# A change to a kernel

A Trainium2 kernel in raw Bass. Each change is traced through the code before it is run; then its result is given, and at the end why.

## The inputs

From the reference program:

~~~python
D_MODEL = 1024
BATCH = 1
SEQ = 1024
DEPTH = 1
HEAD_DIM = 64
D_ATTN = D_MODEL // 2
D_RWKV = D_MODEL - D_ATTN
N_Q_HEADS = D_ATTN // HEAD_DIM
N_KV_HEADS = max(1, N_Q_HEADS // 4)
Q_PER_KV = N_Q_HEADS // N_KV_HEADS
D_KV = N_KV_HEADS * HEAD_DIM
WINDOW = 128
BLOCK = 128
N_BUCKETS = 32
MAX_DISTANCE = 128
N_RWKV_HEADS = D_RWKV // HEAD_DIM
LORA_DECAY = 64
LORA_ICLR = 64
LORA_GATE = 128
RWKV_COLS = 3 * D_RWKV + LORA_DECAY + LORA_ICLR + LORA_GATE
RWKV_SPLITS = (D_RWKV, 2 * D_RWKV, 3 * D_RWKV, 3 * D_RWKV + LORA_DECAY, 3 * D_RWKV + LORA_DECAY + LORA_ICLR)
D_IN = D_ATTN + 2 * D_KV + RWKV_COLS
D_FF = 4 * D_MODEL
CONV_WIDTH = 3
NORM_EPS = 1e-6
GN_EPS = 64e-5
NEG_INF = -1e30
CHUNK = 64
D_MIX = D_MODEL
GLA_W = D_MIX // 2
GLA_HEADS = 4
GLA_DV = GLA_W // GLA_HEADS
GLA_DK = GLA_DV // 2
GLA_QK_W = GLA_HEADS * GLA_DK
GLA_GATE_RANK = 16
GLA_GATE_TAU = 16.0
HGRN_W = D_MIX // 4
HGRN_HEADS = 4
HGRN_DV = HGRN_W // HGRN_HEADS
HGRN_DK = 64
SB_HEADS = 4
def setup_inputs(seed=0):
    out = dict(first_inputs(seed))
    for name, value in second_inputs(seed + 1).items():
        if name != "x":
            out[name + "_2"] = value
    return out
def setup_inputs(seed=0):
    import zlib
    import numpy as np
    out = dict(_drawn_inputs(seed))
    spreads = {}
    factors = {'norm_mix_post': 3.331,
     'norm_ffn_pre': 3.561,
     'norm_ffn_post': 43.399,
     'sinks': 26.303,
     'ln_x_g': 3.662,
     'ln_x_b': 3.699,
     'conv_b': 3.426,
     'b_ada_2': 5.946,
     'w_gla_gate2_2': 3.281,
     'b_gla_gate_2': 8.0,
     'gla_norm_w_2': 72.068,
     'hgrn_norm_w_2': 96.241}
    for name, (base, spread) in spreads.items():
        noise = np.random.default_rng([zlib.crc32(name.encode()), seed]).standard_normal(out[name].shape)
        drawn = base * np.exp(spread * noise) if base else spread * noise
        out[name] = __import__('jax').numpy.asarray(drawn.astype(out[name].dtype))
    for name, factor in factors.items():
        out[name] = (out[name] * factor).astype(out[name].dtype)
    return out
~~~

## The kernel

This version passes the check below. Parts that the changes do not touch are left out, as marked.

~~~python
from contextlib import ExitStack, contextmanager
import numpy as np
import concourse.bass as bass
from concourse import mybir
ACT = mybir.ActivationFunctionType
ALU = mybir.AluOpType
F32 = mybir.dt.float32
F32R = mybir.dt.float32r
U32 = mybir.dt.uint32
AX_X = mybir.AxisListType.X
P = 128
T = 1024
D = 1024
KT = D // P
NB = T // P
RC = 64
# ... lines 17 to 20 left out
SCALE = 64 ** -0.5
N_BUCKETS, MAX_DISTANCE = 32, 128
G_IN, G_OUT, G_FFN = 0, 20, 28
FFN_GROUPS, GROUP = 4, 8
G_IN2 = G_FFN + FFN_GROUPS * 3 * GROUP
N_GATE2, N_CHAN2, N_TOK2 = 8, 13, 8
G_OUT2 = G_IN2 + N_GATE2 + N_CHAN2 + N_TOK2
# ... lines 28 to 43 left out
        self.eng, self.busy = eng, False
# ... lines 45 to 49 left out
    def wait_ge(self, sem, value):
        self.settle()
        self.eng.wait_ge(sem, value)
# ... lines 53 to 64 left out
def build(nc, dr, stop=99):
    with ExitStack() as ctx:
        sems = {}
        def S(name):
            if name not in sems:
                sems[name] = ctx.enter_context(nc.semaphore(name))
            return sems[name]
        def at(name, shape, unit, dt=F32, off=0):
            return nc.alloc_sbuf_tensor_at(name, shape, dt, offset=BASE + int(unit * UNIT) + off)
# ... lines 74 to 76 left out
        x_hi = at("x_hi", [P, KT, T], 6, F32R)
# ... lines 78 to 83 left out
        def par(name, a=0, n=None, p0=0, p1=P):
            c, w = COL[name]
            return cst[p0:p1, c + a:c + a + (w - a if n is None else n)]
# ... lines 87 to 99 left out
        proj = at("proj", [P, 20, T], 22)
# ... lines 101 to 105 left out
        bias = at("bias", [P, 8, 256], 47)
# ... lines 107 to 138 left out
        o1 = proj[:, 6:10, :]
        rk2 = at("rk2", [P, 4, T], 18)
        oc = at("oc", [P, 2, T], 42)
# ... lines 142 to 147 left out
        gv = at("gv", [P, T], 48)
        x2 = at("x2", [P, KT, T], 22)
        proj2 = at("proj2", [P, N_CHAN2, T], 22)
# ... lines 151 to 156 stand in the diff
        g5 = at("g5", [P, 2, T], 14)
        lbt = at("lbt", [P, 2, T], 16)
        pl = Places((10, 22), (43, 49))
        e7 = pl("e7", [P, 2, 7, 4, P])
        s_m = pl("s_m", [P, 2, 8, P])
        zz = pl("zz", [P, 2, 4, P])
# ... lines 163 to 168 left out
        gmask = pl("gmask", [P, 8, P])
# ... lines 170 to 179 left out
        hn_r = at("hn_r", [P, 96], 45, off=512)
        gate_in = at("gate_in", [P, 2, T], 46)
        y2 = at("y2", [P, KT, T], 22)
        x3 = at("x3", [P, KT, T], 30)
        ps = ctx.enter_context(nc.psum_tensor("ps", [P, 8, 512], F32))
        def pair(b):
            return ps[:, b:b + 2, :].rearrange("p a b -> p (a b)")
        def rs_of(n):
            return pair(4 + 2 * (n % 2))
        sm = {}
        for name, w in (("eps", 1), ("silu_c", 8), ("ada", 24), ("omka", 4), ("kn", 64), ("kinv", 64),
                        ("mx", 8), ("nm", 8), ("es", 8), ("den", 8), ("rec", 8), ("lb_d", 2), ("lb_e", 2), ("lb", 2), ("omlb", 2), ("ecl", 8), ("one", 1), ("took", 1), ("took_v", 1)):
# ... lines 192 to 197 left out
        gate_dram = nc.dram_tensor("gate_spill", (8, P, T), F32).ap()
        sq_of = {0: sq_a, 1: sq_a, 2: sq_a, 3: sq_b, 4: sq_b, 5: sq_a}
        pairs_a, pairs_b, pairs_c = (at(f"pairs_{u}", [P, 2, T], u) for u in (30, 38, 34))
# ... lines 201 to 206 stand in the diff
        @block.sync
        def _(sp):
            def load(g, u):
# ... lines 210 to 212 left out
            with sp.Fori(1, N_TILES // 2) as i:
                for u in range(2):
                    g = sp.snap(2 * i + u)
                    src = dr["wall"][bass.ds(g, 1)]
                    sp.wait_ge(S("w_split"), 2 * i + u - 1)
                    load(src, u).then_inc(S(f"w_in{u}"), 16)
# ... lines 219 to 222 left out
        def _(pool):
            def split(g, u, turn, first=False):
# ... lines 225 to 227 left out
                nc.gpsimd.tensor_tensor(w_hi[:, u, :, :], w_raw[:, u, :, :],
                                        sm["one"].unsqueeze(2).to_broadcast([P, KT, P]), ALU.mult).then_inc(S("w_hi_done"), 1)
                pool.wait_ge(S("w_hi_done"), g + 1)
                nc.gpsimd.tensor_tensor(w_lo[:, u, :, :], w_raw[:, u, :, :], w_hi[:, u, :, :].bitcast(F32),
                                        ALU.subtract).then_inc(S("w_split"), 1)
# ... lines 233 to 242 left out
            def exponents(b, s, first=False):
# ... lines 244 to 249 left out
                for l in range(7):
# ... lines 251 to 253 left out
                    tt(e[:, :, 0:hw], ref, c_[:, :, 0:hw], ALU.subtract).then_inc(S("d_done"), 1)
                    tt(e[:, :, hw:], c_[:, :, hw:], ref, ALU.subtract).then_inc(S("d_done"), 1)
# ... lines 256 to 268 left out
        def _(pe):
# ... lines 270 to 387 left out
            def spread(src, m, b0):
                for t in range(NB):
                    for h in range(2):
                        c = (m * NB + t) * 2 + h
                        last = mm(ps[64 * h:64 * h + 64, b0 + t // 4, (t % 4) * P:(t % 4 + 1) * P],
                                  src[:, c:c + 1].to_broadcast([P, 64]), par("ident"), start=True, stop=True)
                return last
# ... lines 395 to 406 left out
            with pe.Fori(0, 8) as i:
# ... lines 408 to 444 left out
                for s in range(2):
# ... lines 446 to 465 left out
                    for m, q in H2:
                        o = ps[q, 7, m * 64:m * 64 + 64]
                        mm(o, st[q, s, m, :], ar[q, s, m, 1, :], start=True, stop=False)
                        mm(o, u_sb[q, m, :], m1[q, s, m, 64:], start=False, stop=False)
# ... lines 470 to 482 stand in the diff
                              par("mean_half"), start=True, stop=True)
                last.then_inc(S("gn_mm"), 1)
            pe.wait_ge(S("gn_rstd"), 1)
            pe.wait_ge(S("oc_done"), 4)
# ... lines 487 to 498 stand in the diff
            gemm(G_OUT, 0, x_hi, x_lo, parts=("x_lo_done", 8))
            gemm(G_OUT + 1, 1, x_hi, x_lo)
            with pe.Fori(G_OUT // 2 + 1, G_FFN // 2) as i:
                for u in range(2):
                    gemm(2 * i + u, u, x_hi, x_lo)
            norm_sum(1)
            norm_sum(2)
            with pe.Fori(0, FFN_GROUPS) as gr:
                with pe.Fori(0, GROUP) as j:
                    g = pe.snap(G_FFN + 3 * GROUP * gr + 2 * j)
                    for u in range(2):
                        gemm(g + u, u, x_hi, x_lo, parts=None if u else ("x_lo_done", 16))
# ... lines 511 to 518 left out
            gemm(G_IN2, 0, x_hi, x_lo, parts=("x_lo_done", 24))
            gemm(G_IN2 + 1, 1, x_hi, x_lo)
            with pe.Fori(G_IN2 // 2 + 1, (G_IN2 + N_GATE2 + N_CHAN2 - 1) // 2) as i:
                for u in range(2):
                    gemm(2 * i + u, u, x_hi, x_lo)
# ... lines 524 to 529 stand in the diff
                    pe.wait_ge(S("turn_cp"), n)
# ... lines 531 to 536 stand in the diff
            with pe.Fori(1, N_TOK2 // 2 - 1) as i:
                for u in range(2):
                    gemm(2 * i + (g0 + 1 + u), (g0 + 1 + u) % 2, x_hi, x_lo)
                    turn2(2 * i + u, u)
# ... lines 541 to 552 stand in the diff
            def gla_block(b, s, last=False):
                if not last:
                    pe.wait_ge(S("kh_done"), b + 1)
                    pe.wait_ge(S("khT_cp"), b + 1)
                    for m in range(4):
                        i_ = nc.tensor.transpose(ps[:, 6, m * P:(m + 1) * P], kh[:, m, :], par("ident"))
                    i_.then_inc(S("khT_mm"), 1)
                for l in range(8):
                    if l < 7:
                        pe.wait_ge(S("z_done"), 7 * b + l + 1)
                    pe.wait_ge(S("lev_cp"), 8 * b + l + 1)
                    n = P // 2 if l < 7 else P
# ... lines 565 to 575 stand in the diff
                        pe.wait_ge(S("st2_upd"), b + 1)
                        for h in range(4):
                            q = slice(64 * (h % 2), 64 * (h % 2) + 64)
                            mm(ps[q, 7, (h // 2) * P:(h // 2 + 1) * P], kh[:, h // 2, q], v_b[:, s, h, :],
                               start=True, stop=True)
                            i_ = mm(ps[q, 7, 256 + (h // 2) * 64:256 + (h // 2) * 64 + 64], kh[:, 2 + h // 2, q],
                                    v_b[:, s, 4 + h // 2, q], start=True, stop=True)
                        i_.then_inc(S("ds2_mm"), 1)
# ... lines 584 to 591 left out
                for h in range(4):
# ... lines 593 to 595 left out
                    i_ = mm(o, st2[q, 256 + (h // 2) * 64:256 + (h // 2) * 64 + 64], qe[q, s, 2 + h // 2, :],
                            start=False, stop=True)
                i_.then_inc(S("o2_mm"), 1)
# ... lines 599 to 646 left out
            for k in range(6):
                pe.wait_ge(S("hn_sq"), k + 1)
                for t in range(NB):
                    last = mm(ps[:, 0, (k * NB + t) * 2:(k * NB + t) * 2 + 2], sq_h[:, k % 2, t * P:(t + 1) * P],
                              par("mean2") if k < 4 else par("mean_half"), start=True, stop=True)
                last.then_inc(S("hn_mm"), 1)
            pe.wait_ge(S("hn_rstd"), 1)
            for k in range(6):
                if k >= 2:
                    pe.wait_ge(S("hn_out"), k - 1)
                spread(hn_r, k, 2 + 2 * (k % 2)).then_inc(S("hn_bc"), 1)
            if stop <= 5:
                return
            g0 = G_OUT2
            gemm(g0, g0 % 2, x_hi, x_lo, parts=("x_lo_done", 32))
            gemm(g0 + 1, (g0 + 1) % 2, x_hi, x_lo)
            with pe.Fori(1, 4) as i:
                for u in range(2):
                    gemm(2 * i + (g0 + u), (g0 + u) % 2, x_hi, x_lo)
            norm_sum(5)
        @block.scalar
        def _(eng):
            act = InOrder(eng)
            fn = act.op(nc.scalar.activation)
            def copy(out, in_):
                return fn(out, in_, ACT.Copy)
# ... lines 673 to 675 left out
            def norm(n, src, ready):
                for k in range(KT):
# ... lines 678 to 680 left out
                    fn(sq_of[n][:, k % 2, :], src(k), ACT.Square).then_inc(S("norm_sq"), 1)
                act.wait_ge(S("norm_mm"), 4 * n + 4)
                fn(rs_of(n), rs_of(n), ACT.Sqrt, bias=sm["eps"]).then_inc(S("norm_root"), 1)
            def high(n, src, sem):
                for k in range(KT):
                    if sem:
                        act.wait_ge(S(sem), 8 * n + k + 1)
                    copy(x_hi[:, k, :], src(k)).then_inc(S("x_hi_done"), 1)
# ... lines 689 to 699 left out
            fn(sm["silu_c"], par("c"), ACT.Silu).then_inc(S("c_silu"), 1)
            norm(0, lambda k: x_in[:, k, :], lambda k: act.wait_ge(S(f"x_in{k // 4}"), 16))
            act.wait_ge(S("bias_mm"), 1)
            copy(bias_row[0:8, :], ps[0:8, 0, 0:384]).then_inc(S("bias_cp"), 1)
            act.wait_ge(S("bias_cp"), 1)
            act.dma_start(bias_dram, bias_row[0:8, :].unsqueeze(1).to_broadcast([8, P, 384])).then_inc(S("bias_out"), 16)
# ... lines 706 to 711 left out
            for g in range(6):
# ... lines 713 to 715 left out
                copy(proj[:, g, :] if g < 5 else raw[:, 1, :], pair(2 * (g % 2))).then_inc(S("gemm_evac"), 1)
            act.wait_ge(S("turn_mm"), 1)
            copy(proj[:, 5, :], pair(4)).then_inc(S("turn_cp"), 1)
            for g in (6, 7):
                act.wait_ge(S("gemm_mm"), g + 1)
                copy(raw[:, g % 2, :], pair(2 * (g % 2))).then_inc(S("gemm_evac"), 1)
# ... lines 722 to 774 left out
            def key_squares(m):
# ... lines 776 to 778 left out
                fn(tt_[:, m % 2, :], kkn[:, m, :], ACT.Square).then_inc(S("kn_sq"), 1)
            def rates(m):
# ... lines 781 to 784 left out
                fn(kka[:, m, :], pair(2), ACT.Sigmoid, bias=par("a0", m, 1)).then_inc(S("lora_sig"), 1)
# ... lines 786 to 788 left out
            fn(proj[:, 19, :], proj[:, 19, :], ACT.Sigmoid).then_inc(S("lora_act"), 1)
# ... lines 790 to 793 left out
            fn(sm["kn"], ps[:, 4, 0:64], ACT.Sqrt).then_inc(S("kn_sqrt"), 1)
# ... lines 795 to 802 left out
            def prepare(c, s):
# ... lines 804 to 806 left out
                copy(v_ch[:, s, :, :], proj[:, 14:18, t]).then_inc(S("ch_exp"), 1)
            def chunk_pair(i, last=False):
# ... lines 809 to 812 left out
                for l in range(5):
                    for s in range(2):
                        act.wait_ge(S(f"y_mm{s}"), 5 * i + l + 1)
                        copy(y_sb[:, s, :, :], ps[:, 4 * s, 0:256]).then_inc(S(f"y_cp{s}"), 1)
                for s in range(2):
                    c = 2 * i + s
                    act.wait_ge(S("rhs_mm"), c + 1)
                    copy(rhs[:, :, :], ps[:, 6, 0:256]).then_inc(S("rhs_cp"), 1)
# ... lines 821 to 824 left out
                    copy(o1[:, :, bass.ds(c * RC, RC)], ps[:, 7, 0:256].rearrange("p (m t) -> p m t", t=RC))\
# ... lines 826 to 832 left out
            with act.Fori(0, 7) as i:
                chunk_pair(i)
# ... lines 835 to 840 stand in the diff
                    act.wait_ge(S("gn_mm"), m - 1)
                fn(osq[:, m % 2, :], pair(2 * (m % 2)), ACT.Square).then_inc(S("gn_sq"), 1)
            act.wait_ge(S("gn_var"), 1)
# ... lines 844 to 851 stand in the diff
            def y1_tile(k):
                g = G_OUT + k
                act.wait_ge(S("gemm_mm"), g + 1)
                copy(y1[:, k, :], pair(2 * (g % 2))).then_inc(S("gemm_evac"), 1)
# ... lines 856 to 860 left out
            eng.preload_act_table_set("gelu_apprx_tanh_and_others")
            with act.Fori(0, FFN_GROUPS) as gr:
                with act.Fori(0, GROUP) as j:
                    p = act.snap(GROUP * gr + j)
                    g = act.snap(G_FFN + 3 * GROUP * gr + 2 * j)
                    for u, dst in enumerate((cg, cv)):
# ... lines 867 to 869 left out
                        fn(dst[:, :], pair(2 * u), ACT.Identity, bias=par("conv_b")[:, bass.ds(col, 1)],
                           scale=par("conv_w")[:, bass.ds(128 + col, 1)]).then_inc(S("conv_a"), 1)
                    act.wait_ge(S("gemm_evac"), g + 1)
                    fn(cg[:, :], cg[:, :], ACT.Gelu_apprx_tanh).then_inc(S("gelu"), 1)
                    act.wait_ge(S("prod"), p + 2)
                    copy(f_hi[:, bass.ds(j, 1), :], gv[:, :].unsqueeze(1)).then_inc(S("f_hi_done"), 1)
            act.wait_ge(S("gemm_mm"), G_IN2)
            act.dma_start(x2[:, :, :], x1_dram.rearrange("p (k t) -> p k t", t=T)).then_inc(S("x1_back"), 16)
            act.wait_ge(S("gemm_evac"), G_IN2)
# ... lines 879 to 885 left out
            for k in range(N_GATE2):
                g = G_IN2 + k
                if k >= 2:
                    act.wait_ge(S(f"gate_out{k % 2}"), 16 * (k // 2))
                act.wait_ge(S("gemm_mm"), g + 1)
                fn(gate_st[:, k % 2, :], pair(2 * (g % 2)), ACT.Silu).then_inc(S("gemm_evac"), 1)
                act.wait_ge(S("gemm_evac"), g + 1)
                act.dma_start(gate_dram[k], gate_st[:, k % 2, :]).then_inc(S(f"gate_out{k % 2}"), 16)
            for k in range(N_CHAN2):
                g = G_IN2 + N_GATE2 + k
                act.wait_ge(S("gemm_mm"), g + 1)
                if k in (0, 1, 9, 10):
                    i_ = fn(proj2[:, k, :], pair(2 * (g % 2)), ACT.Copy, scale=SCALE)
# ... lines 899 to 904 stand in the diff
            for k in range(N_TOK2):
                g = G_IN2 + N_GATE2 + N_CHAN2 + k
                act.wait_ge(S("gemm_mm"), g + 1)
# ... lines 908 to 933 stand in the diff
                        .then_inc(S("lbt_ln"), 1)
                    act.wait_ge(S("fb_read"), m - 1)
                    fn(src, src, ACT.Sigmoid, scale=-1.0).then_inc(S("kb_sig"), 1)
            act.wait_ge(S("lsig"), 4)
            act.dma_start(gmask[:, :, :], dr["gmask"].rearrange("p (l t) -> p l t", t=P)).then_inc(S("gmask_in"), 16)
            act.sem_inc(S("khT_cp"), 1)
            act.sem_inc(S("o2_cp"), 1)
            act.wait_ge(S("kb_done"), 2)
            def stage(b, s):
                t = bass.ds(b * P, P)
                copy(c_b[:, s, :, :], c4[:, :, t])
                copy(k_b[:, s, :, :], proj2[:, 4:8, t])
                copy(q_b[:, s, :, :], proj2[:, 0:4, t])
                copy(v_b[:, s, :, :], v2[:, 0:6, :, :].rearrange("p j t c -> p j (t c)")[:, :, t]).then_inc(S("blk_stage"), 1)
            def exponentials(b, s, early=False):
                act.wait_ge(S("d_done"), 15 * b + 1)
                fn(e_end[:, :, :], e_end[:, :, :], ACT.Exp)
                fn(qe[:, s, :, :], c_b[:, s, :, :], ACT.Exp).then_inc(S("e_done"), 1)
                for l in range(7):
                    act.wait_ge(S("d_done"), 15 * b + 2 * l + 3)
                    fn(e7[:, s, l, :, :], e7[:, s, l, :, :], ACT.Exp).then_inc(S("e_done"), 1)
                if not early:
                    act.wait_ge(S("st2_upd"), b)
                fn(sm["ecl"][:, 4 * s:4 * s + 4].unsqueeze(2), c_b[:, s, :, P - 1:P], ACT.Exp).then_inc(S("ecl_done"), 1)
            def gla_block(b, s, first=False, last=False):
                if not last:
                    stage(b + 1, 1 - s)
                    act.wait_ge(S("khT_mm"), b + 1)
                    copy(kh[:, :, :], ps[:, 6, :].rearrange("p (m c) -> p m c", c=P)).then_inc(S("khT_cp"), 1)
# ... lines 963 to 965 left out
                for h in range(2):
# ... lines 967 to 969 left out
                    i_ = copy(proj2[q, 4:6, t], ps[q, 4 + h, 256:].rearrange("p (m t) -> p m t", t=P))
                i_.then_inc(S("o2_cp"), 1)
# ... lines 972 to 983 left out
            def soft(n):
# ... lines 985 to 992 left out
                fn(a, a, ACT.Ln, bias=1.0).then_inc(S("sb_ln"), 1)
            def take_out(h):
                act.wait_ge(S("sb_pv"), NB * (h + 1))
                q = slice(64 * (h % 2), 64 * (h % 2) + 64)
                copy(proj2[q, 9 + h // 2, :], pair(4 + 2 * (h // 2))[q, :]).then_inc(S("oc2_cp"), 1)
            soft(0)
            soft(1)
            for n, (h, b) in enumerate(steps):
# ... lines 1001 to 1003 left out
                fn(wts[:, n % 2, b * P:], pair(2 * (n % 2))[:, b * P:], ACT.Exp).then_inc(S("sb_w"), 1)
# ... lines 1005 to 1009 left out
            for k in range(6):
# ... lines 1011 to 1013 left out
                    act.wait_ge(S("o2_cp"), 9)
                fn(sq_h[:, k % 2, :], proj2[:, k, :], ACT.Square).then_inc(S("hn_sq"), 1)
# ... lines 1016 to 1028 stand in the diff
            act.dma_start(x3[:, :, :], x2_dram.rearrange("p (k t) -> p k t", t=T)).then_inc(S("x2_back"), 16)
            def y2_tile(k):
                g = G_OUT2 + k
                act.wait_ge(S("gemm_mm"), g + 1)
                copy(y2[:, k, :], pair(2 * (g % 2))).then_inc(S("gemm_evac"), 1)
# ... lines 1034 to 1040 left out
        def _(eng):
            dve = InOrder(eng)
            tt, ts, stt = (dve.op(f) for f in (nc.vector.tensor_tensor, nc.vector.tensor_scalar,
                                               nc.vector.scalar_tensor_tensor))
            vcopy, memset, reciprocal, scan, reduce_max, copy_pred = (dve.op(f) for f in (
# ... lines 1046 to 1050 left out
            def norm_pair(n, j):
# ... lines 1052 to 1054 left out
                tt(pairs_of[n][:, j % 2, :], sq_of[n][:, 0, :], sq_of[n][:, 1, :], ALU.add).then_inc(S("norm_pair"), 1)
# ... lines 1056 to 1058 left out
            def low(n, k, src):
                dve.wait_ge(S("x_hi_done"), 8 * n + k + 1)
                tt(x_lo[:, k, :], src, x_hi[:, k, :].bitcast(F32), ALU.subtract).then_inc(S("x_lo_done"), 1)
            def apply(n, k, buf, src, gain, shift=None):
                i_ = stt(buf[:, k % 2, :], src(k), gain(k), rs_of(n), ALU.mult, ALU.mult)
                if shift is not None:
                    i_ = ts(buf[:, k % 2, :], buf[:, k % 2, :], shift(k), None, ALU.add)
                i_.then_inc(S("h_done"), 1)
# ... lines 1067 to 1073 left out
            def modulation(n):
# ... lines 1075 to 1077 left out
                if k == 0:
                    i_ = ts(acc, w, sm["silu_c"][:, 0:1], None, ALU.mult)
                else:
                    i_ = stt(acc, w, sm["silu_c"][:, k:k + 1], acc, ALU.mult, ALU.add)
                i_.then_inc(S("ada_acc"), 1)
# ... lines 1083 to 1090 left out
            ts(sm["ada"][:, 8:16], sm["ada"][:, 8:16], 1.0, None, ALU.add).then_inc(S("ada_done"), 1)
# ... lines 1092 to 1109 left out
            def attend(b, s, first=False):
                k0 = P if first else 0
                n = 2 * P - k0
                for g in range(2):
# ... lines 1114 to 1117 left out
                    for x in range(2):
                        i_ = stt(sc[:, g, 2 * x:2 * x + 2, k0:],
# ... lines 1120 to 1167 left out
            def prepare(c, s):
# ... lines 1169 to 1173 left out
                tt(k_ch[:, s, :, :], proj[:, 10:14, t], e_pos[:, s, :, :], ALU.mult).then_inc(S("ch_prep"), 1)
# ... lines 1175 to 1190 left out
            def chunk_pair(i, last=False):
# ... lines 1192 to 1203 left out
                for s in range(2):
# ... lines 1205 to 1211 left out
                    tt(st[:, 1 - s, :, :], st[:, s, :, :], ps[:, 6, 0:256].rearrange("p (m c) -> p m c", c=RC),
                          ALU.add)
                    tt(st[:, 1 - s, :, :], st[:, 1 - s, :, :], e_neg[:, s, :, RC:].to_broadcast([P, 4, RC]),
                       ALU.mult).then_inc(S("st_upd"), 1)
                if not last:
                    prepare(2 * i + 3, 1)
            for s in range(2):
                prepare(s, s)
# ... lines 1220 to 1225 stand in the diff
            dve.wait_ge(S("gn_mm"), 4)
            ts(sm["kn"], ps[:, 4, 0:64], GN_EPS, None, ALU.add)
            reciprocal(sm["kn"], sm["kn"]).then_inc(S("gn_var"), 1)
# ... lines 1229 to 1242 stand in the diff
            dve.wait_ge(S("x_again"), 16)
            for k in range(KT):
                stt(nrm_a[:, k % 2, :], y1[:, k, :], par("g_mix_post", k, 1), rs_of(1), ALU.mult, ALU.mult)
                tt(x1[:, k, :], x1[:, k, :], nrm_a[:, k % 2, :], ALU.add).then_inc(S("x1_done"), 1)
# ... lines 1247 to 1252 left out
            with dve.Fori(0, FFN_GROUPS) as gr:
                with dve.Fori(0, GROUP) as j:
                    p = dve.snap(GROUP * gr + j)
                    g = dve.snap(G_FFN + 3 * GROUP * gr + 2 * j)
                    for u, dst in enumerate((cg, cv)):
# ... lines 1258 to 1261 left out
                        stt(dst[:, 2:], pair(2 * u)[:, 0:T - 2], par("conv_w")[:, bass.ds(col, 1)], dst[:, 2:],
                            ALU.mult, ALU.add).then_inc(S("gemm_evac"), 1)
                    dve.wait_ge(S("gelu"), p + 1)
                    dve.wait_ge(S("gemm_evac"), g + 2)
                    tt(gv[:, :], cg[:, :], cv[:, :], ALU.mult).then_inc(S("prod"), 1)
                    dve.wait_ge(S("f_hi_done"), p + 1)
                    tt(f_lo[:, bass.ds(j, 1), :], gv[:, :].unsqueeze(1), f_hi[:, bass.ds(j, 1), :].bitcast(F32),
                       ALU.subtract).then_inc(S("f_lo_done"), 1)
                with dve.Fori(0, GROUP // 2) as j:
                    g = dve.snap(G_FFN + 3 * GROUP * gr + 2 * GROUP + 2 * j)
                    for u in range(2):
# ... lines 1273 to 1275 left out
                        tt(f, f, pair(2 * u), ALU.add).then_inc(S("gemm_evac"), 1)
# ... lines 1277 to 1280 left out
            for k in range(KT):
                stt(nrm_b[:, k % 2, :], f_acc[:, k, :], par("g_ffn_post", k, 1), rs_of(3), ALU.mult, ALU.mult)
                tt(x2[:, k, :], x2[:, k, :], nrm_b[:, k % 2, :], ALU.add).then_inc(S("x2_done"), 1)
# ... lines 1284 to 1290 left out
            tt(sm["lb_d"], par("lb"), par("lb"), ALU.subtract).then_inc(S("lb_d"), 1)
            dve.wait_ge(S("lb_e"), 1)
            reciprocal(sm["lb"], sm["lb_e"])
# ... lines 1294 to 1319 stand in the diff
                        .then_inc(S("kb_done"), 1)
            dve.wait_ge(S("lsig"), 4)
            dve.wait_ge(S("gmask_in"), 16)
            memset(s_m[:, :, :, :], 0.0)
# ... lines 1324 to 1326 left out
            def update_state(b, s):
# ... lines 1328 to 1330 left out
                for m in range(4):
                    w, at0 = (P, m * P) if m < 2 else (64, 256 + (m - 2) * 64)
                    i_ = stt(st2[:, at0:at0 + w], st2[:, at0:at0 + w], sm["ecl"][:, 4 * s + m:4 * s + m + 1],
                             ps[:, 7, at0:at0 + w], ALU.mult, ALU.add)
                i_.then_inc(S("st2_upd"), 1)
            def gla_block(b, s, first=False, last=False):
                def level_into_scores(l):
# ... lines 1338 to 1351 stand in the diff
                    i_.then_inc(S("lev_cp"), 1)
                dve.wait_ge(S("e_done"), 8 * b + 1)
                dve.wait_ge(S("ds2_mm"), b + 1)
                tt(kh[:, :, :], e_end[:, :, :], k_b[:, s, :, :], ALU.mult).then_inc(S("kh_done"), 1)
                tt(qe[:, s, :, :], qe[:, s, :, :], q_b[:, s, :, :], ALU.mult)
                for l in range(7):
# ... lines 1358 to 1360 left out
                    z, e = blocks(zz[:, l % 2, :, :], 2 * hw), blocks(e7[:, s, l, :, :], 2 * hw)
# ... lines 1362 to 1402 left out
            ts(hn_v[:, :], ps[:, 0, 0:96], EPS, None, ALU.add)
            reciprocal(hn_v[:, :], hn_v[:, :]).then_inc(S("hn_var"), 1)
            dve.wait_ge(S("oc2_cp"), 4)
            for k in range(KT):
                if k < 6:
                    dve.wait_ge(S("hn_bc"), k + 1)
                    w = par("gla_w") if k < 4 else par("hgrn_w")
                    stt(o_a[k], proj2[:, k, :], w, pair(2 + 2 * (k % 2)), ALU.mult, ALU.mult)\
                        .then_inc(S("hn_out"), 1)
                    dve.wait_ge(S("hn_out"), k + 1)
                    src = o_a[k]
                else:
# ... lines 1415 to 1422 stand in the diff
            for k in range(KT):
                dve.wait_ge(S("gemm_evac"), G_OUT2 + k + 1)
                stt(x3[:, k, :], y2[:, k, :], sm["ada"][:, 16 + k:17 + k], x3[:, k, :], ALU.mult, ALU.add)\
# ... lines 1426 to 1429 left out
            for k in range(KT):
                stt(y2[:, k, :], x3[:, k, :], par("final_w", k, 1), rs_of(5), ALU.mult, ALU.mult).then_inc(S("out_done"), 1)
def kernel(**inputs):
# ... lines 1433 to 1472 left out
    w_gla2 = np.zeros((P, 256), np.float32)
# ... lines 1474 to 1477 left out
    values = dict(
# ... lines 1479 to 1485 left out
        lb=cols(f["hgrn_lb_logits_2"][0]), final_w=cols(f["final_norm_w_2"]),
# ... lines 1487 to 1491 left out
        w_gla2=w_gla2, onehot=onehot, rel_bias=rel_bias)
# ... lines 1493 to 1503 left out
    gmask = np.concatenate([lv[64 >> i] for i in range(7)] + [np.eye(P, dtype=bool)], 1).astype(np.float32)
    sbmask = np.concatenate([-(n[:, None] >= n[None, :]).astype(np.float32), -np.ones((P, P), np.float32),
                             (n[:, None] < n[None, :]).astype(np.float32)], 1)
    scan = np.concatenate([np.tile((np.arange(T) % w != 0).astype(np.float32), (P, 1)) for w in (RC, P)], 1)
# ... lines 1508 to 1512 left out
    dr = {k: nc.dram_tensor(k, v.shape, mybir.dt.from_np(v.dtype), kind="ExternalInput").ap() for k, v in arrays.items()}
    dr["out"] = nc.dram_tensor("out", (P, KT * T), F32, kind="ExternalOutput").ap()
# ... lines 1515 to 1517 left out
~~~

## The check

Each version is built for the chip and then run in the instruction-level simulator with its race detector on. The run must end, and the outputs must be finite and agree with the reference within bounds. A version can fail by a data race, a semaphore race, a deadlock, NaN or inf, wrong values, a read of memory that it has not written, or a refusal by the build. The simulator fills memory that was never written with NaN and refuses most reads of bytes that still belong to an earlier tile. The race detector takes semaphore waits and drains, with what follows from them, as order. Queue order serves between TensorE's matmuls and transposes, except in the row-tile case below; on another engine it does not order a compute instruction's write after an earlier compute instruction's read, whatever the distance. It also counts as data races, when nothing orders them, two engines on one PSUM bank and 32-partition quadrant, reads included; two matmuls from different row tiles of one tiling mode into one bank and quadrant; and two Pool instructions in which different Q7 cores both read or both write the same 16 partitions, the cores being counted from each operand's start partition. A wait on an engine's compute instruction covers its earlier compute instructions. Most reads of SBUF or PSUM bytes last written under another tensor's name are refused, padding included.

## Change 1, to the kernel above

~~~diff
--- before.py
+++ after.py
@@ -151,6 +151,8 @@
         v2 = at("v2", [P, 8, NB, P], 35)
         gate_st = at("gate_st", [P, 2, T], 43)
         to_turn = at("to_turn", [P, 2, T], 45)
+        ls_t = at("ls_t", [P, 2, T], 43)
+        la = at("la", [P, 2, T], 47)
         c4 = at("c4", [P, 4, T], 6)
         smask2 = at("smask2", [P, T], 10)
         g4 = at("g4", [P, 2, T], 12)
@@ -201,6 +203,8 @@
         pairs_of = {0: pairs_a, 1: pairs_b, 2: pairs_b, 3: pairs_c, 4: pairs_c, 5: pairs_b}
         mix_src = [proj[:, k, :] for k in range(4)] + [o1[:, k, :] for k in range(4)]
         o_a = [proj2[:, k, :] for k in range(6)] + [proj2[:, 9 + k, :] for k in range(2)]
+        def reach(l):
+            return (P // 2, 3 * P // 4)[l] if l < 2 else P
         def blocks(x, w):
             return x.rearrange("p a (n w) -> p (a n) w", w=w)
         block = ctx.enter_context(nc.Block())
@@ -470,13 +474,17 @@
                         last = mm(o, vk_tok[q, s, 0, m, :], m2[q, s, m, 64:], start=False, stop=True)
                     last.then_inc(S("o_mm"), 1)
             pe.wait_ge(S("o_cp"), 17)
-            for m in range(4):
+            def centered(m):
                 if m >= 2:
                     pe.wait_ge(S("oc_done"), m - 1)
                 for h in range(2):
                     last = mm(ps[:, 2 * (m % 2) + h, :], par("center"), o1[:, m, h * 512:(h + 1) * 512],
                               start=True, stop=True)
                 last.then_inc(S("cen_mm"), 1)
+            centered(0)
+            for m in range(4):
+                if m < 3:
+                    centered(m + 1)
                 pe.wait_ge(S("gn_sq"), m + 1)
                 for t in range(NB):
                     last = mm(ps[:, 4, (m * NB + t) * 2:(m * NB + t) * 2 + 2], osq[:, m % 2, t * P:(t + 1) * P],
@@ -487,12 +495,17 @@
             pe.wait_ge(S("rk_back"), 16)
             for m in range(4):
                 if m:
+                    pe.wait_ge(S("inv_used"), m)
+                spread(sm["kinv"], m, 0)
+                if m:
+                    pe.wait_ge(S("bonus_used"), m)
+                for h in range(2):
+                    mm(ps[:, 2 + h, :], par("halves"), rk2[:, m, h * 512:(h + 1) * 512], start=True, stop=True)
+                if m:
                     pe.wait_ge(S("of_done"), m)
-                spread(sm["kinv"], m, 0)
                 for h in range(2):
-                    t = slice(h * 512, (h + 1) * 512)
-                    mm(ps[:, 2 + h, :], par("halves"), rk2[:, m, t], start=True, stop=True)
-                    last = mm(ps[:, 5 + h, :], par("w_gate", m * P, P), proj[:, 19, t], start=True, stop=True)
+                    last = mm(ps[:, 5 + h, :], par("w_gate", m * P, P), proj[:, 19, h * 512:(h + 1) * 512],
+                              start=True, stop=True)
                 last.then_inc(S("fin_mm"), 1)
             if stop <= 3:
                 return
@@ -524,6 +537,12 @@
             g = G_IN2 + N_GATE2 + N_CHAN2 - 1
             gemm(g, g % 2, x_hi, x_lo)
             g0 = g + 1
+            pe.wait_ge(S("gemm_evac"), G_IN2 + N_GATE2 + 9)
+            for m in range(2):
+                for h in range(2):
+                    last = mm(ps[:, 4 + 2 * m + h, :], par("w_gla2", m * P, P, 0, 16), proj2[0:16, 8, h * 512:(h + 1) * 512],
+                              start=True, stop=True)
+                last.then_inc(S("gla_mm"), 1)
             def turn2(n, u, first=False):
                 pe.wait_ge(S("gemm_evac"), n + (g0 + 1))
                 if not first:
@@ -531,6 +550,7 @@
                 turn(to_turn[:, u, :], 4 + 2 * u)
             gemm(g0, g0 % 2, x_hi, x_lo)
             gemm(g0 + 1, (g0 + 1) % 2, x_hi, x_lo)
+            pe.wait_ge(S("gla_cp"), 2)
             turn2(0, 0, first=True)
             gemm(g0 + 2, g0 % 2, x_hi, x_lo)
             turn2(1, 1, first=True)
@@ -541,12 +561,6 @@
             gemm(g0 + N_TOK2 - 1, (g0 + 1) % 2, x_hi, x_lo)
             for n in (N_TOK2 - 2, N_TOK2 - 1):
                 turn2(n, n % 2)
-            pe.wait_ge(S("gemm_evac"), G_OUT2)
-            for m in range(2):
-                for h in range(2):
-                    last = mm(ps[:, 2 * m + h, :], par("w_gla2", m * P, P, 0, 16), proj2[0:16, 8, h * 512:(h + 1) * 512],
-                              start=True, stop=True)
-                last.then_inc(S("gla_mm"), 1)
             pe.wait_ge(S("lsig"), 4)
             pe.sem_inc(S("lev_mm"), 2)
             pe.sem_inc(S("ds2_mm"), 1)
@@ -565,11 +579,11 @@
                     for h in range(8):
                         q = slice(64 * (h % 2), 64 * (h % 2) + 64)
                         if l < 7:
-                            lh = zz[q, l % 2, h // 2, :]
-                            rh = lh.rearrange("p (n w) -> p n w", w=P >> l)[:, :, 64 >> l:]
+                            lh = zz[q, l % 2, h // 2, 0:reach(l)]
+                            rh = zz[q, l % 2, h // 2, :].rearrange("p (n w) -> p n w", w=P >> l)[:, :, 64 >> l:]
                         else:
                             lh, rh = k_b[q, s, h // 2, :], q_b[q, s, h // 2, :]
-                        i_ = mm(ps[:, 2 * (l % 2) + h % 2, (h // 2) * n:(h // 2 + 1) * n], lh, rh, start=True, stop=True)
+                        i_ = mm(ps[0:reach(l), 2 * (l % 2) + h % 2, (h // 2) * n:(h // 2 + 1) * n], lh, rh, start=True, stop=True)
                     i_.then_inc(S("lev_mm"), 1)
                     if l == 4 and not last:
                         pe.wait_ge(S("khT_cp"), b + 2)
@@ -835,6 +849,8 @@
             chunk_pair(7, last=True)
             act.wait_ge(S("st_upd"), 17)
             act.dma_start(rk2[:, :, :], rk_dram.rearrange("p (m t) -> p m t", t=T)).then_inc(S("rk_back"), 16)
+            for k in range(4):
+                copy(x_hi[:, k, :], mix_src[k]).then_inc(S("x_hi_done"), 1)
             for m in range(4):
                 act.wait_ge(S("cen_mm"), m + 1)
                 if m >= 2:
@@ -844,8 +860,8 @@
             fn(sm["kinv"], sm["kn"], ACT.Sqrt).then_inc(S("gn_rstd"), 1)
             if stop <= 3:
                 return
-            act.wait_ge(S("of_done"), 4)
-            for k in range(KT):
+            for k in range(4, KT):
+                act.wait_ge(S("of_done"), k - 3)
                 copy(x_hi[:, k, :], mix_src[k]).then_inc(S("x_hi_done"), 1)
             act.wait_ge(S("x_lo_done"), 16)
             act.dma_start(x1[:, :, :], dr["xT"].rearrange("p (k t) -> p k t", t=T)).then_inc(S("x_again"), 16)
@@ -899,6 +915,18 @@
                 else:
                     i_ = fn(proj2[:, k, :], pair(2 * (g % 2)), ACT.Silu if k in (2, 3) else ACT.Copy)
                 i_.then_inc(S("gemm_evac"), 1)
+            for m in range(2):
+                act.wait_ge(S("gla_mm"), m + 1)
+                fn(la[:, m, :], pair(4 + 2 * m), ACT.Identity, bias=par("b_gla", m, 1)).then_inc(S("gla_cp"), 1)
+            act.wait_ge(S("lb_d"), 1)
+            eng.preload_act_table_set("natural_log_exp_and_others")
+            fn(sm["lb_e"], sm["lb_d"], ACT.Exp).then_inc(S("lb_e"), 1)
+            def softplus_part(out, src):
+                fn(out, src, ACT.Abs)
+                fn(out, out, ACT.Exp, scale=-1.0)
+                fn(out, out, ACT.Ln, bias=1.0).then_inc(S("ls_ln"), 1)
+            for u in range(2):
+                act.wait_ge(S(f"gate_out{u}"), 16 * N_GATE2 // 2)
             def turned(n):
                 act.wait_ge(S("turn_mm"), n + 2)
                 copy(v2[:, n, :, :].rearrange("p t c -> p (t c)"), pair(4 + 2 * (n % 2))).then_inc(S("turn_cp"), 1)
@@ -908,26 +936,17 @@
                 copy(to_turn[:, k % 2, :], pair(2 * (g % 2))).then_inc(S("gemm_evac"), 1)
                 if k:
                     turned(k - 1)
+                if k < 2:
+                    softplus_part(ls_t[:, k, :], la[:, k, :])
             turned(N_TOK2 - 1)
             act.wait_ge(S("x_lo_done"), 32)
             act.wait_ge(S("gemm_mm"), G_OUT2)
             act.dma_start(smask2[:, :], dr["scan"][:, T:2 * T]).then_inc(S("smask2_in"), 16)
-            act.wait_ge(S("lb_d"), 1)
-            eng.preload_act_table_set("natural_log_exp_and_others")
-            fn(sm["lb_e"], sm["lb_d"], ACT.Exp).then_inc(S("lb_e"), 1)
-            for m in range(4):
-                if m < 2:
-                    act.wait_ge(S("gla_mm"), 2)
-                    src, b_ = pair(2 * m), par("b_gla", m, 1)
-                else:
-                    act.wait_ge(S("gemm_evac"), G_OUT2)
-                    src, b_ = proj2[:, 4 + m, :], 0.0
-                if m >= 2:
-                    act.wait_ge(S("lsig"), m - 1)
-                fn(g4[:, m % 2, :], src, ACT.Abs, bias=b_)
-                fn(g4[:, m % 2, :], g4[:, m % 2, :], ACT.Exp, scale=-1.0)
-                fn(g4[:, m % 2, :], g4[:, m % 2, :], ACT.Ln, bias=1.0).then_inc(S("ls_ln"), 1)
-                if m >= 2:
+            act.wait_ge(S("gemm_evac"), G_OUT2)
+            for m in range(2, 4):
+                src = proj2[:, 4 + m, :]
+                softplus_part(g4[:, m % 2, :], src)
+                if True:
                     fn(lbt[:, m % 2, :], src, ACT.Exp, scale=-1.0).then_inc(S("lbt_exp"), 1)
                     act.wait_ge(S("lbt_min"), m - 1)
                     fn(lbt[:, m % 2, :], lbt[:, m % 2, :], ACT.Ln, bias=1.0, scale=sm["lb"][:, m - 2:m - 1])\
@@ -1016,13 +1035,13 @@
             act.wait_ge(S("hn_var"), 1)
             fn(hn_r[:, :], hn_v[:, :], ACT.Sqrt).then_inc(S("hn_rstd"), 1)
             act.wait_ge(S("oc2_cp"), 4)
-            for k in range(KT):
+            for k in range(KT + 2):
                 if k >= 2:
                     act.wait_ge(S("gate_used"), k - 1)
-                act.dma_start(gate_in[:, k % 2, :], gate_dram[k]).then_inc(S(f"gate_back{k % 2}"), 16)
-            for k in range(KT):
-                act.wait_ge(S("gate_used"), k + 1)
-                copy(x_hi[:, k, :], o_a[k]).then_inc(S("x_hi_done"), 1)
+                if k < KT:
+                    act.dma_start(gate_in[:, k % 2, :], gate_dram[k]).then_inc(S(f"gate_back{k % 2}"), 16)
+                if k >= 2:
+                    copy(x_hi[:, k - 2, :], o_a[k - 2]).then_inc(S("x_hi_done"), 1)
             if stop <= 5:
                 return
             act.wait_ge(S("x_lo_done"), 40)
@@ -1220,6 +1239,8 @@
             with dve.Fori(0, 7) as i:
                 chunk_pair(i)
             chunk_pair(7, last=True)
+            for k in range(4):
+                low(1, k, mix_src[k])
             for m in range(4):
                 dve.wait_ge(S("gn_sq"), m + 1)
                 vcopy(o1[:, m, :], pair(2 * (m % 2))).then_inc(S("oc_done"), 1)
@@ -1229,14 +1250,13 @@
             dve.wait_ge(S("oc_done"), 4)
             for m in range(4):
                 dve.wait_ge(S("fin_mm"), m + 1)
-                stt(o1[:, m, :], o1[:, m, :], par("ln_g", m, 1), pair(0), ALU.mult, ALU.mult)
-                tt(oc[:, m % 2, :], pair(2), proj[:, 14 + m, :], ALU.mult)
+                stt(o1[:, m, :], o1[:, m, :], par("ln_g", m, 1), pair(0), ALU.mult, ALU.mult).then_inc(S("inv_used"), 1)
+                tt(oc[:, m % 2, :], pair(2), proj[:, 14 + m, :], ALU.mult).then_inc(S("bonus_used"), 1)
                 stt(o1[:, m, :], o1[:, m, :], par("ln_b", m, 1), oc[:, m % 2, :], ALU.add, ALU.add)
                 tt(o1[:, m, :], o1[:, m, :], pair(5), ALU.mult).then_inc(S("of_done"), 1)
-            if stop <= 3:
-                return
-            for k in range(KT):
-                low(1, k, mix_src[k])
+                if m:
+                    low(1, 3 + m, mix_src[3 + m])
+            low(1, 7, mix_src[7])
             for j in range(4):
                 norm_pair(1, j)
             norm_inverse(1)
@@ -1294,26 +1314,24 @@
             tt(sm["lb_e"], sm["lb"], sm["lb_e"], ALU.mult)
             tt(sm["lb"], sm["lb_e"], sm["lb_e"], ALU.subtract)
             ts(sm["omlb"], sm["lb"], -1.0, 1.0, ALU.mult, ALU.add)
+            for m in range(2):
+                dve.wait_ge(S("ls_ln"), m + 1)
+                ts(la[:, m, :], la[:, m, :], 0.0, None, ALU.min)
+                tt(la[:, m, :], la[:, m, :], ls_t[:, m, :], ALU.subtract)
+                ts(la[:, m, :], la[:, m, :], 1.0 / 16.0, None, ALU.mult)
             dve.wait_ge(S("smask2_in"), 16)
             for m in range(4):
-                dve.wait_ge(S("ls_ln"), m + 1)
                 if m < 2:
-                    src, b_ = pair(2 * m), par("b_gla", m, 1)
+                    decay = la[:, m, :]
                 else:
-                    src, b_ = proj2[:, 4 + m, :], 0.0
-                ts(g5[:, m % 2, :], src, b_, 0.0, ALU.add, ALU.min)
-                if m < 2:
-                    tt(g5[:, m % 2, :], g5[:, m % 2, :], g4[:, m % 2, :], ALU.subtract)
-                    ts(g5[:, m % 2, :], g5[:, m % 2, :], 1.0 / 16.0, None, ALU.mult)
-                else:
+                    decay, src = g5[:, m % 2, :], proj2[:, 4 + m, :]
+                    dve.wait_ge(S("ls_ln"), m + 1)
+                    stt(decay, src, 0.0, g4[:, m % 2, :], ALU.min, ALU.subtract).then_inc(S("fb_read"), 1)
                     dve.wait_ge(S("lbt_exp"), m - 1)
                     ts(lbt[:, m % 2, :], lbt[:, m % 2, :], 1e18, None, ALU.min).then_inc(S("lbt_min"), 1)
-                    tt(g5[:, m % 2, :], g5[:, m % 2, :], g4[:, m % 2, :], ALU.subtract).then_inc(S("fb_read"), 1)
-                    dve.wait_ge(S("fb_read"), m - 1)
                     dve.wait_ge(S("lbt_ln"), m - 1)
-                    tt(g5[:, m % 2, :], g5[:, m % 2, :], lbt[:, m % 2, :], ALU.add)
-                scan(c4[:, m, :], smask2[:, :], g5[:, m % 2, :], 0.0, ALU.mult, ALU.add)\
-                    .then_inc(S("lsig"), 1)
+                    tt(decay, decay, lbt[:, m % 2, :], ALU.add)
+                scan(c4[:, m, :], smask2[:, :], decay, 0.0, ALU.mult, ALU.add).then_inc(S("lsig"), 1)
                 if m >= 2:
                     dve.wait_ge(S("kb_sig"), m - 1)
                     ts(proj2[:, 4 + m, :], proj2[:, 4 + m, :], sm["omlb"][:, m - 2:m - 1], None, ALU.mult)\
@@ -1338,14 +1356,15 @@
                     dve.wait_ge(S("lev_mm"), 8 * b + l + 3)
                     ts(sm["took_v"], sm["one"], 1.0, None, ALU.mult)
                     for x in range(2):
-                        out, mask = s_m[:, s, 4 * x:4 * x + 4, :], gmask[:, l:l + 1, :].bitcast(U32)
+                        r = slice(0, reach(l))
+                        out, mask = s_m[r, s, 4 * x:4 * x + 4, :], gmask[r, l:l + 1, :].bitcast(U32)
                         if l < 7:
                             w = P >> l
                             n = P // w
                             i_ = copy_pred(
                                 out.rearrange("p h (n w) -> p h n w", w=w)[:, :, :, w // 2:],
-                                mask.rearrange("p h (n w) -> p h n w", w=w)[:, :, :, w // 2:].to_broadcast([P, 4, n, w // 2]),
-                                ps[:, 2 * (l % 2) + x, 0:256].rearrange("p (h n w) -> p h n w", h=4, n=n))
+                                mask.rearrange("p h (n w) -> p h n w", w=w)[:, :, :, w // 2:].to_broadcast([reach(l), 4, n, w // 2]),
+                                ps[r, 2 * (l % 2) + x, 0:256].rearrange("p (h n w) -> p h n w", h=4, n=n))
                         else:
                             i_ = copy_pred(out, mask.to_broadcast([P, 4, P]),
                                            ps[:, 2 * (l % 2) + x, :].rearrange("p (h t) -> p h t", t=P))
@@ -1415,8 +1434,9 @@
                     src = proj2[:, 9 + k - 6, :]
                 dve.wait_ge(S(f"gate_back{k % 2}"), 16 * (k // 2 + 1))
                 tt(o_a[k], src, gate_in[:, k % 2, :], ALU.mult).then_inc(S("gate_used"), 1)
-            for k in range(KT):
-                low(4, k, o_a[k])
+                if k:
+                    low(4, k - 1, o_a[k - 1])
+            low(4, KT - 1, o_a[KT - 1])
             if stop <= 5:
                 return
             dve.wait_ge(S("x2_back"), 16)
~~~

### Trace

1. The hunks in order.
- Allocations: `ls_t` (units 43-45) and `la` (47-49).
- `reach(l)` gives 64, 96, then 128.
- PE group norm: `centered(m+1)` is issued ahead, banks 0-3, statistics in bank 4.
- PE final stage: waits on `inv_used`, `bonus_used`, `of_done` for banks 0-1, 2-3, 5-6.
- PE gate matmuls `w_gla2` move to banks 4-7, with new `gla_cp`; the old block goes.
- PE level matmuls use M = `reach(l)`.
- ACT: `x_hi[0:4]` is copied before the group norm, `x_hi[4:8]` per `of_done`.
- ACT: the gate bias copy moves ahead of the token tiles and softplus among them; only m = 2, 3 remain in the late loop.
- ACT: the `gate_in` loads and `x_hi` copies merge.
- DVE: `low(1,0..3)` goes before the group norm, the rest into the final loop; decays from `la`; `copy_pred` shortened; `low(4,k-1)` goes into the gating loop.

2. Space of `ls_t`. It shares bytes with `gate_st`. ACT waits `gate_out{u}` for 16*8//2 = 64, four DMAs per slot, before the first `ls_t` write. `to_turn` is 45-47, so it is disjoint. `la` at 47-49 shares bytes with `gv` and `bias`, whose users precede the G_IN2 gemms. `gmask` may land in 43-49, but its DMA follows `lsig` 4, and the last `la` read is the scan that gives `lsig` 2. Closed.

3. Gate matmuls. Tile 8 of `proj2` is gemm G_IN2+16, so its evacuation makes the count G_IN2+17 = `G_IN2 + N_GATE2 + 9`. Banks 4-7 were last used by the norm inverses, whose DVE readers precede `x_lo_done` 32. PE holds `turn2(0)` and `turn2(1)` until `gla_cp` 2. ACT reaches that copy after 13 channel tiles; PE needs at most those evacuations for gemms g0 and g0+1. No cycle shows. The removed `gemm_evac` G_OUT2 wait is replaced through `lsig` 4: the m = 3 scan follows `ls_ln` 4, which ACT gives after all evacuations.

4. Decay counts. `ls_ln` rises to 1 and 2 in the token loop, 3 and 4 in the late loop; DVE waits m+1 each time. `g5` is over the likely `x_lo` range and is written only after `ls_ln` 3, which follows ACT's `gemm_mm` G_OUT2. `c4[0]` follows `smask2_in`, issued after the same wait. The value min(x,0) - ln(1+exp(-|x|)) is kept, with `b_gla` folded into `la`. `sm["lb"]` is ready before `lbt_min`. Closed.

5. `reach`. Level 0 keys are rows 0-63; level 1 keys are 0-31 and 64-95, so 96 rows suffice. Later levels keep 128. The mask is zero above those rows, and `memset(s_m)` gave zeros there. The matmul writes exactly the rows DVE reads. Heads of row tile 0 use the even bank and heads of row tile 64 the odd one, so row tiles do not meet in a bank. The mask shape [reach,1,n,w/2] broadcasts to [reach,4,n,w/2]. Closed.

6. Group norm pipeline. PE: `centered(0)`, `centered(1)`, statistics 0; `centered(2)` waits `oc_done` 1; `centered(3)` waits `oc_done` 2. DVE gives `oc_done` 1 after `gn_sq` 1, which needs only `cen_mm` 1. No cycle. Slot reuse of `osq` is held by ACT's `gn_mm` m-1. Whether `osq` lies under `x_hi[0:4]` or `x_lo[0:4]` is in left-out lines.

7. `rk2` against `x_lo`. If `x_lo` is at 14, then `x_lo[4]` is `rk2[0]`. `low(1,4)` runs in trip m = 1, after `fin_mm` 2; `low(1,7)` after `fin_mm` 4. Each `rk2` tile has been read by then. `x_hi_done` 13 for k = 4 follows `of_done` 1, so no deadlock.

8. Final stage inside the loop. For m = 1, `spread` into banks 0-1 waits `inv_used` 1, `halves` into 2-3 waits `bonus_used` 1, and gate into 5-6 waits `of_done` 1. For m = 3 the waits are 3, 3, 3. These protect the loop's own reuse.

9. What protects banks 0-1 after m = 3? PE goes on to `gemm(G_OUT, 0, x_hi, x_lo, parts=("x_lo_done", 8))`. G_OUT = 20, and ACT evacuates tile 20 from `pair(0)`, banks 0-1. DVE in trip 3 reads `pair(0)` in the `stt` that gives `inv_used` 4. No printed PE line waits `inv_used` 4 or `of_done` 4. Before the change every `low(1,k)` stood after the final loop, so `x_lo_done` 9 implied that DVE had read banks 0-1 for the last time. Now `low(1,0)` to `low(1,3)` run before the group norm, and counts 9-12 are reached long before trip 3.

10. Can the gemm's other waits close this? Its body is left out. The base 8 and the keyword `parts` indicate a wait of 8+k+1 before each part, which makes the first part wait only 9. Its evacuation wait concerns ACT copies of earlier projection tiles, and its weight wait concerns Pool. Neither follows DVE's trip 3. Only a wait for all eight parts before the first matmul would restore the order. On the per-part form, PE's first matmul into bank 0 follows its `fin_mm` 4 matmul directly, while DVE starts reading bank 0 upon `fin_mm` 4. The Trainium skill's PSUM page says that a TensorE write and a VectorE read on one bank and quadrant at once is an error that the hardware does not arbitrate.

11. The same at G_OUT2 = 28+96+29 = 153. It is odd, so the gemm uses `pair(2)`. DVE's k = 4 reads `pair(2)`. PE's last `spread` (k = 5) waits `hn_out` 4, which covers k = 0..3 only. `low(4,0)` now comes in DVE trip 1, so `x_lo_done` 33 no longer implies that the k = 4 read is done. Formerly it did. This is a second unordered pair of the same kind.

12. Merged ACT loop at the end: trip k loads gate k after `gate_used` k-1, then copies tile k-2. DVE trip k = 1 ends with `low(4,0)`, needing the first copy, which ACT makes in trip 2 after `gate_used` 1. DVE trip 2 needs gate 2, issued in that same trip. No deadlock.

13. Weighing. Sizes, masks, counts and the gate move hold. The likely first fault is the G_OUT gemm writing banks 0-1 beside DVE's last `pair(0)` read, an order that only the late `low(1,k)` gave; the 153 gemm repeats it. The reservation is the left-out gemm body. The forecast is a data race on a PSUM bank.

Verdict before the run: it fails with a data race (chance of passing: 17 in 100).

### Result

The version failed with a data race.

~~~text
PsumBankConflict: PSUM bank conflict (core 0): DVE READ(ps) and the earlier PE WRITE(ps) both use PSUM bank 0, partitions 0-31, and nothing orders them: the earlier instruction is PE instruction #5036 and engine DVE is only synchronized with PE instructions through #5031.
Prior Instruction I-1894 :  PE Matmult out=[dt.float32@ps_set:[[4096, 128], [1, 512]]] in=[dt.float32r@x_hi_52_set:[[8192, 128], [1, 512]], dt.float32r@w_lo_51_set:[[2048, 128], [1, 128]]] start_tensor_calc=False stop_tensor_calc=False tile_size=(128, 128) tile_position=(0, 0) 
Current Instruction I-7633 : DVE TensorScalarPtr wait:S[fin_mm]>=4 out=[dt.float32@proj_63_set+9216:[[20480, 128], [1, 1024]]] in=[dt.float32@proj_63_set+9216:[[20480, 128], [1, 1024]], dt.float32@cst_56_set+69:[[2445, 128], [1, 1]], dt.float32@ps_set:[[4096, 128], [1, 1024]]] op0=AluOpType.mult reverse0=False op1=AluOpType.mult reverse1=False apply_transpose=False is_tensor_scalar_addr=False is_scalar_tensor_tensor=True is_tensor_tensor_scan=False negate_second_output=False  update:S[inv_used]++1
~~~

## Trying a fix

Steps 9 and 10 found this fault: PE #5036 is a G_OUT matmul writing bank 0, and DVE I-7633, the `inv_used` `stt` with `fin_mm` 4, is ordered only through PE #5031. PE needs `inv_used` 4. Step 11's G_OUT2 pair on `pair(2)` needs `hn_out` 5.

~~~diff
--- before.py
+++ after.py
@@ -510,4 +510,5 @@
             if stop <= 3:
                 return
+            pe.wait_ge(S("inv_used"), 4)
             gemm(G_OUT, 0, x_hi, x_lo, parts=("x_lo_done", 8))
             gemm(G_OUT + 1, 1, x_hi, x_lo)
@@ -673,4 +674,5 @@
                 return
             g0 = G_OUT2
+            pe.wait_ge(S("hn_out"), 5)
             gemm(g0, g0 % 2, x_hi, x_lo, parts=("x_lo_done", 32))
             gemm(g0 + 1, (g0 + 1) % 2, x_hi, x_lo)
~~~

The fourth `inv_used` follows the last `pair(0)` read, and the fifth `hn_out` follows the last `pair(2)` read, so both gemms start on free banks. Banks 2-3 at G_OUT + 1 likely follow `x_lo_done` 16, which the first gemm needs for its last part. Neither new count depends on the gemm that it holds, so no deadlock should arise. The risk is a later fault in the gate, level or buffer changes, which the run never reached. Chance of passing: 80 in 100.

The patched version passed the check.

The run confirms that the `inv_used` 4 wait closes the reported race. Nothing of the change is undone, and the patch cures the fault. It gives up the start of the G_OUT gemm beside DVE's last `pair(0)` read. The `hn_out` 5 wait closes step 11's pair by the printed lines, but no run tested it alone. That banks 2-3 are covered rests on the left-out `gemm` body. The patched version was not run on a chip.

## Why change 1 failed

The deciding rule, in the check's text, is that accesses of two engines to one PSUM bank and quadrant must be ordered, reads included. Before the change all eight `low(1, k)` stood after the final loop, so the first `x_lo_done` beyond 8 also protected `pair(0)`.

On a chip. The Trainium skill's PSUM page says a simultaneous access raises `PSUM_COLLISION`, and colliding readers mostly get wrong data. A run on the chip can go wrong when the two overlap.

The trace in hindsight. The forecast before the run was right. Steps 9 and 10 decided it: no PE wait on `inv_used` 4, and early `low` counts. Step 10 rested on the left-out `gemm` body; the message settles that its waits do not restore the order. Its claim that only a wait for all eight parts would restore it is too strict: `low(1, 6)` already stands in trip 3 after the `stt` that gives `inv_used` 4, so a wait for `x_lo_done` 15 before the first matmul would do. Step 1 was also loose: `low(1, 7)` and `low(4, KT - 1)` stand after their loops, not in them.

Step 11 agrees with the printed code: `pair(2 + 2 * (k % 2))` gives `pair(2)` at k = 4, and the last `spread` waits only `hn_out` 4. The failing run stopped at the first conflict and did not show that second pair; the patched version orders it before any run could show it.

Step 8 spoke only of the loop's own reuse. Banks 2-3 needed no wait of their own in the patched version: the first gemm reads all of `x_lo`, so it likely waits `x_lo_done` 16, and `low(1, 7)` comes after `bonus_used` 4. Step 7's `x_lo` place was a guess, and step 6 left the place of `osq` open.

To carry over. When producer work such as `low(1, k)` is moved ahead of a loop that still reads PSUM, check which consumer wait on its semaphore also protected those banks, and whether any remaining wait covers the loop's last read.
